# A change to a kernel

A Trainium2 kernel in raw Bass. Each change is traced through the code before it is run; then its result is given, and at the end why.

## The inputs

From the reference program:

~~~python
D_MODEL = 1024
BATCH = 1
SEQ = 1024
DEPTH = 1
DEC_BATCH = 1
DEC_SEQ = 512
PAST_LEN = 128
MIX_WIDTH = D_MODEL
HEAD_DIM = 64
D_FOURIER = MIX_WIDTH // 2
D_LRU = MIX_WIDTH - D_FOURIER
N_FOURIER_HEADS = D_FOURIER // HEAD_DIM
N_LRU_HEADS = D_LRU // HEAD_DIM
D_IN = D_FOURIER + 2 * D_LRU
CONV_WIDTH = 4
CONV_PAD_LEFT = 2
CONV_PAD_RIGHT = CONV_WIDTH - 1 - CONV_PAD_LEFT
LRU_C = 8.0
D_FF = 4 * D_MODEL
N_MOD = 6
EPS = 1e-6
kernel_name = "hybrid_fnet_rglru_adaln_encoder"
_drawn_inputs = setup_inputs
def setup_inputs(seed: int = 0) -> dict:
    key = jax.random.key(seed)
    ks = jax.random.split(key, 24)
    f32 = jnp.float32
    nrm = lambda k, shape, scale: (jax.random.normal(k, shape, f32) * scale).astype(f32)
    a0 = jax.random.uniform(ks[18], (DEPTH, 2, D_LRU), f32, 0.9, 0.999)
    return {
        "x_prompt": nrm(ks[0], (BATCH, SEQ, D_MODEL), 1.0),
        "x_sample": nrm(ks[1], (DEC_BATCH, DEC_SEQ, D_MODEL), 1.0),
        "c_prompt": nrm(ks[2], (BATCH, D_MODEL), 1.0),
        "c_sample": nrm(ks[3], (DEC_BATCH, D_MODEL), 1.0),
        "g_mix": 1.0 + nrm(ks[4], (DEPTH, D_MODEL), 0.02),
        "g_mlp": 1.0 + nrm(ks[5], (DEPTH, D_MODEL), 0.02),
        "w_mod": nrm(ks[6], (DEPTH, D_MODEL, N_MOD * D_MODEL), 0.5 * D_MODEL ** -0.5),
        "b_mod": nrm(ks[7], (DEPTH, N_MOD * D_MODEL), 0.02),
        "w_in": nrm(ks[8], (DEPTH, D_MODEL, D_IN), D_MODEL ** -0.5),
        "w_fourier": nrm(ks[9], (DEPTH, N_FOURIER_HEADS, HEAD_DIM, HEAD_DIM), HEAD_DIM ** -0.5),
        "conv_w": nrm(ks[10], (DEPTH, CONV_WIDTH, D_LRU), 0.5),
        "conv_b": nrm(ks[11], (DEPTH, D_LRU), 0.02),
        "w_rgate": nrm(ks[12], (DEPTH, 2, N_LRU_HEADS, HEAD_DIM, HEAD_DIM), HEAD_DIM ** -0.5),
        "b_rgate": nrm(ks[13], (DEPTH, 2, N_LRU_HEADS, HEAD_DIM), 0.02),
        "w_igate": nrm(ks[14], (DEPTH, 2, N_LRU_HEADS, HEAD_DIM, HEAD_DIM), HEAD_DIM ** -0.5),
        "b_igate": nrm(ks[15], (DEPTH, 2, N_LRU_HEADS, HEAD_DIM), 0.02),
        "lru_lambda": jnp.log(a0) - jnp.log1p(-a0),
        "w_out": nrm(ks[16], (DEPTH, MIX_WIDTH, D_MODEL), MIX_WIDTH ** -0.5),
        "w_ff1": nrm(ks[17], (DEPTH, D_MODEL, D_FF), D_MODEL ** -0.5),
        "w_ff2": nrm(ks[19], (DEPTH, D_FF, D_MODEL), D_FF ** -0.5),
        "g_final": 1.0 + nrm(ks[20], (D_MODEL,), 0.02),
    }
def setup_inputs(seed=0):
    import zlib
    import numpy as np
    out = dict(_drawn_inputs(seed))
    spreads = {}
    factors = {'g_mix': 8.0,
     'g_mlp': 18.057,
     'conv_b': 3.863,
     'b_rgate': 23.038,
     'b_igate': 8.0,
     'g_final': 8.049}
    for name, (base, spread) in spreads.items():
        noise = np.random.default_rng([zlib.crc32(name.encode()), seed]).standard_normal(out[name].shape)
        drawn = base * np.exp(spread * noise) if base else spread * noise
        out[name] = __import__('jax').numpy.asarray(drawn.astype(out[name].dtype))
    for name, factor in factors.items():
        out[name] = (out[name] * factor).astype(out[name].dtype)
    return out
~~~

## The kernel

This version passes the check below. Parts that the changes do not touch are left out, as marked.

~~~python
from contextlib import ExitStack
import numpy as np
import concourse.bass as bass
from concourse import mybir
F32 = mybir.dt.float32
F32R = mybir.dt.float32r
ALU = mybir.AluOpType
ACT = mybir.ActivationFunctionType
AX = mybir.AxisListType
P = 128
CH = 512
SEQS = (1024, 512)
OFFS = (0, 1024)
T = sum(SEQS)
NCH = T // CH
SEQ_OF = (0, 0, 1)
D = 1024
KD = D // P
DF = 512
FT = DF // P
# ... lines 21 to 27 left out
NMOD = 6
NTILE = 3 * FT
TILES = [FT + j // 2 if j % 2 == 0 else 2 * FT + j // 2 for j in range(2 * FT)] + list(range(FT))
PADL, PADR = 2, 1
UPAD = (0, PADL + SEQS[0] + PADR)
UPADW = UPAD[1] + PADL + SEQS[1] + PADR
V_C = 0
V_BMOD = V_C + 2 * KD
V_GMIX = V_BMOD + NMOD * KD
V_GMLP = V_GMIX + KD
V_GFIN = V_GMLP + KD
V_CONVW = V_GFIN + KD
V_CONVB = V_CONVW + 4 * FT
V_BR = V_CONVB + FT
V_BI = V_BR + 2 * FT
V_LAM = V_BI + 2 * FT
NV = V_LAM + 2 * FT
SHIFT1, SCALE1, GATE1, SHIFT2, SCALE2, GATE2 = range(NMOD)
def build_encoder(nc, vec_d, xT_d, w_mod_d, w_in_d, w_gate_d, w_four_d, w_out_d, w_ff1_d, w_ff2_d,
                  dft_head_d, dft_seq_d, yT_d):
    ctx = ExitStack()
    def sem(name):
        return ctx.enter_context(nc.semaphore(name))
    base = (nc.sbuf_base + 31) // 32 * 32
    at = {}
    def place(name, shape, dtype, offset):
        at[name] = offset
        return nc.alloc_sbuf_tensor_at(name, shape, dtype, offset=offset)
    cur = [base]
    def fixed(name, shape, dtype=F32):
        t = place(name, shape, dtype, cur[0])
        cur[0] += (4 * int(np.prod(shape[1:])) + 31) // 32 * 32
        return t
    vec = fixed("vec", [P, NV])
# ... lines 62 to 66 left out
    mod = fixed("mod", [P, NMOD, KD, 2])
    amp1 = fixed("amp1", [P, KD, 2])
    amp2 = fixed("amp2", [P, KD, 2])
# ... lines 70 to 78 stand in the diff
    hi_f = place("hi_f", [P, NCH, FT, CH], F32R, A0)
    lo_f = place("lo_f", [P, NCH, FT, CH], F32R, A0 + HALF)
    hi_r = place("hi_r", [P, NCH, FT, CH], F32R, A0 + 2 * HALF)
    lo_r = place("lo_r", [P, NCH, FT, CH], F32R, A0 + 3 * HALF)
    X0 = A0 + 4 * HALF
    W0 = X0 + 2 * HALF
# ... lines 85 to 89 left out
    rr = place("rr", [P, T], F32, X0)
    ii = place("ii", [P, T], F32, X0 + QT)
    aa = place("aa", [P, T], F32, X0 + 2 * QT)
    qq = place("qq", [P, T], F32, X0 + 3 * QT)
    uc = place("uc", [P, T], F32, X0 + 4 * QT)
    hf = place("hf", [P, T], F32, X0 + 5 * QT)
    uc_hi = place("uc_hi", [P, T], F32R, X0 + 6 * QT)
    uc_lo = place("uc_lo", [P, T], F32R, X0 + 7 * QT)
    yr = place("yr", [P, FT, T], F32, W0)
    u_pad = place("u_pad", [P, UPADW], F32, W0 + HALF)
    s0 = W0 + HALF + (4 * UPADW + 31) // 32 * 32
    mod_raw = place("mod_raw", [P, 2, 2048], F32, s0)
    ab_hi = place("ab_hi", [P, 2, FT, P], F32R, s0)
    ab_lo = place("ab_lo", [P, 2, FT, P], F32R, s0 + 4096)
    a_f32 = place("a_f32", [P, FT, P], F32, s0 + 8192)
# ... lines 105 to 108 left out
    s2 = s1 + 16384
    win_raw = place("win_raw", [P, KD * P], F32, s2)
    s3 = s2 + 4096
    wg_hi = place("wg_hi", [P, 4, P], F32R, s3)
    wg_lo = place("wg_lo", [P, 4, P], F32R, s3 + 2048)
    wg_raw = place("wg_raw", [P, 4 * P], F32, s3 + 4096)
    assert s3 + 6144 <= nc.sbuf_usable_end
    n1_sq = [place(f"n1_sq{i}", [P, CH], F32, W0 + 2048 * i) for i in range(2)]
# ... lines 117 to 140 stand in the diff
    n_acc = place("n_acc", [P, CH], F32, s2 + 2048)
    w1_hi = place("w1_hi", [P, KD, FB], F32R, W0)
    w1_lo = place("w1_lo", [P, KD, FB], F32R, W0 + 8192)
    w2_hi = place("w2_hi", [P, JB, D], F32R, W0 + 16384)
    w2_lo = place("w2_lo", [P, JB, D], F32R, W0 + 24576)
    w12_raw = place("w12_raw", [P, KD * FB], F32, W0 + 32768)
# ... lines 147 to 158 stand in the diff
    silu_c = sem("silu_c")
    lam_exp = sem("lam_exp")
# ... lines 161 to 167 stand in the diff
    amp_set = sem("amp_set")
    lru_ix = sem("lru_ix")
# ... lines 170 to 180 left out
    mod_cols = sem("mod_cols")
    win_hi_done, win_lo_done = sem("win_hi_done"), sem("win_lo_done")
    wg_hi_done, wg_lo_done = sem("wg_hi_done"), sem("wg_lo_done")
    in_mm = sem("in_mm")
    in_evac = sem("in_evac")
    conv_done = sem("conv_done")
    gate_mm = sem("gate_mm")
    gate_sig = sem("gate_sig")
# ... lines 189 to 200 stand in the diff
    eo_mm = sem("eo_mm")
    e_done = sem("e_done")
    eo_done = sem("eo_done")
    tab_hi_done, tab_lo_done = sem("tab_hi_done"), sem("tab_lo_done")
    mixr_hi, mixr_lo = sem("mixr_hi"), sem("mixr_lo")
    mixf_hi, mixf_lo = sem("mixf_hi"), sem("mixf_lo")
    wo_hi_done, wo_lo_done = sem("wo_hi_done"), sem("wo_lo_done")
    out_mm = sem("out_mm")
    out_evac = sem("out_evac")
# ... lines 210 to 215 left out
    y_done = sem("y_done")
    def after(eng, s, value):
# ... lines 218 to 228 stand in the diff
        sp.dma_start(vec[:], vec_d).then_inc(ld_vec, 16)
        for c in range(NCH):
            sp.dma_start(x[:, c, :, :], xT_d[:, c * CH:(c + 1) * CH].rearrange("(k p) n -> p k n", p=P)
# ... lines 232 to 242 left out
        for j in range(NTILE):
# ... lines 244 to 250 left out
                sp.wait_ge(wg_lo_done, f)
                sp.dma_start(wg_raw[:], w_gate_d[f]).then_inc(ld_wg, 16)
# ... lines 253 to 277 stand in the diff
        sp.dma_start(w12_raw[:], w1_src[0]).then_inc(ld_w12, 16)
        sp.wait_ge(w1_lo_done, 1)
        sp.dma_start(w12_raw[:], w2_src[0]).then_inc(ld_w12, 16)
        with sp.Fori(1, NB) as b:
            sp.wait_ge(w2_lo_done, b)
# ... lines 283 to 288 left out
        for c in range(NCH):
            for half in range(2):
                sp.wait_ge(y_done, c * KD + 4 * half + 4)
                rows = yT_d[half * 4 * P:(half + 1) * 4 * P, c * CH:(c + 1) * CH]
                sp.dma_start(rows.rearrange("(k p) n -> p k n", p=P), x[:, c, 4 * half:4 * half + 4, :]
                             ).then_inc(st_y[half], 16)
# ... lines 295 to 297 left out
        for half in range(2):
            sp.wait_ge(st_y[half], n_st[half])
    @block.tensor
    def _(pe):
        def three(out, w_hi, w_lo, v_hi, v_lo, first, last):
            pe.matmul(out, w_lo, v_hi, start=first, stop=False)
            pe.matmul(out, w_hi, v_lo, start=False, stop=False)
            return pe.matmul(out, w_hi, v_hi, start=False, stop=last)
# ... lines 306 to 311 left out
        def mod_step(s):
# ... lines 313 to 316 left out
            for q in range(4):
                m = pe.matmul(bank[MB][32 * q:32 * q + 32, :], c_silu[:, k, :],
                              mod_raw[:, s % 2, q * CH:(q + 1) * CH], start=(k == 0), stop=(k == KD - 1),
                              skip_group_check=True)
            m.then_inc(mod_mm, 1)
# ... lines 322 to 329 stand in the diff
        def in_tile(j, c):
            n = NCH * j + c
            if n >= 4:
                pe.wait_ge(in_evac, n - 3)
            pe.wait_ge(win_lo_done, j + 1)
            for k in range(KD):
                if j == 0:
                    pe.wait_ge(hlo_done, c * KD + k + 1)
# ... lines 338 to 355 stand in the diff
        pe.wait_ge(silu_c, 1)
        for s in range(KD):
            mod_step(s)
        mod_transpose(0)
# ... lines 360 to 377 stand in the diff
        BP, BQ, BS, BE, BO, BT = 0, 1, 2, 3, 4, 5
        def pq(f):
            if f == 0:
                pe.wait_ge(in_evac, NCH * NTILE)
                pe.wait_ge(ab_set, 1)
# ... lines 383 to 400 stand in the diff
            pe.wait_ge(tab_lo_done, 8)
            if f == 0:
                pe.wait_ge(ab_set, 1)
            for t in range(2):
                if f > 0:
                    pe.wait_ge(eo_done, 3 * (f - 1) + 1)
# ... lines 407 to 409 left out
            m.then_inc(eo_mm, 1)
            if f > 0:
                pe.wait_ge(eo_done, 3 * f)
# ... lines 413 to 417 left out
            m.then_inc(eo_mm, 1)
        pq(0)
# ... lines 420 to 425 stand in the diff
                k = FT * (1 - half) + kk
                q = half * KD + d
# ... lines 428 to 436 stand in the diff
            pe.wait_ge(wo_lo_done, KD + d + 1)
            pe.wait_ge(mixf_lo, FT)
            out_half(0, d, 1, d, False, True).then_inc(out_mm, 1)
        pe.wait_ge(mixf_lo, FT * NCH)
        for c in range(1, NCH):
            for d in range(KD):
# ... lines 443 to 445 left out
                out_half(c, d, 1, n % 6, False, True).then_inc(out_mm, 1)
# ... lines 447 to 482 left out
        mlp_block(NB - 1, "norm3")
# ... lines 484 to 494 stand in the diff
                m = n * KD + k
                if first:
# ... lines 497 to 499 left out
                    dst = n1_acc if k == 0 else n1_sq[k % 2]
                else:
# ... lines 502 to 505 left out
                    if k == 0:
                        act.wait_ge(norm_mm, n)
                        if n == NCH:
                            act.wait_ge(wo_lo_done, 16)
# ... lines 510 to 525 left out
        def split_win_hi(j):
            act.wait_ge(ld_win, 16 * (j + 1))
            if j >= 2:
                act.wait_ge(in_mm, NCH * (j - 1))
            act.activation(win_hi[j % 2][:].rearrange("p k m -> p (k m)"), win_raw[:], ACT.Copy
                           ).then_inc(win_hi_done, 1)
        def split_wg_hi(f):
            act.wait_ge(ld_wg, 16 * (f + 1))
            after(act, gate_mm, 4 * NCH * f)
            act.activation(wg_hi[:].rearrange("p g m -> p (g m)"), wg_raw[:], ACT.Copy).then_inc(wg_hi_done, 1)
# ... lines 536 to 544 left out
        def mod_copy(r):
            act.wait_ge(mod_mm, KD * (r + 1))
            if r > 0:
                act.wait_ge(mod_tr, r)
            act.activation(mod_row[:], bank[MB][:], ACT.Copy).then_inc(mod_rows, 1)
# ... lines 550 to 564 left out
        def evac_in(j):
            for c in range(NCH):
                n = NCH * j + c
                act.wait_ge(in_mm, n + 1)
                src = bank[n % 4][:]
                cols = slice(c * CH, (c + 1) * CH)
                if j < 2 * FT and j % 2 == 0:
# ... lines 572 to 574 left out
                    act.activation(u_pad[:, o:o + CH], src, ACT.Copy).then_inc(in_evac, 1)
                elif j < 2 * FT:
                    act.activation(yr[:, j // 2, cols], src, ACT.Gelu_apprx_tanh).then_inc(in_evac, 1)
                else:
# ... lines 579 to 666 stand in the diff
                src = bank[3][:] if s == 0 else bank[5][:, 0:256]
# ... lines 668 to 704 stand in the diff
            for k in range(KD):
                m = n * KD + k
                act.wait_ge(xn_done, m + 1)
                act.activation(n_sq[k % 2][:], n_sq[k % 2][:], ACT.Identity, bias=mod[:, SHIFT2, k, s:s + 1],
                               scale=amp2[:, k, s:s + 1]).then_inc(h_done, 1)
                act.wait_ge(h_done, m + 1)
                act.activation(hi(c, k), n_sq[k % 2][:], ACT.Copy).then_inc(hhi_done, 1)
        def split_w(b, which):
            dst, done, used = ((w1_hi, w1_hi_done, None), (w2_hi, w2_hi_done, None))[which]
            act.wait_ge(ld_w12, 16 * (2 * b + which + 1))
            if isinstance(b, int) and b == 0:
                act.wait_ge(out_mm, (NCH - 1) * KD + 4 if which == 0 else NCH * KD)
# ... lines 717 to 759 left out
    def _(dve):
        own = [0]
        def chain(ins):
            own[0] += 1
            ins.then_inc(dve_own, 1)
            dve.wait_ge(dve_own, own[0])
# ... lines 766 to 779 left out
        def amplitude(dst, g, scale):
            for s in range(2):
                m = dve.scalar_tensor_tensor(dst[:, :, s], mod[:, scale, :, s], 1.0, vec[:, g:g + KD], ALU.add,
                                             ALU.mult)
            m.then_inc(amp_set, 1)
        def mod_columns(r):
            dve.wait_ge(mod_tr, r + 1)
            src = bank[NBK][:].rearrange("p (b i h s) -> p i h b s", b=4, i=2, h=2)
            bm = vec[:, V_BMOD + 2 * r * KD:V_BMOD + 2 * (r + 1) * KD].rearrange("p (i h b) -> p i h b", i=2, h=2)
            dst = mod[:, 2 * r:2 * r + 2, :, :].rearrange("p i (h b) s -> p i h b s", h=2)
            for s in range(2):
                for i in range(2):
                    m = dve.tensor_tensor(dst[:, i, :, :, s], src[:, i, :, :, s], bm[:, i], ALU.add)
            m.then_inc(mod_cols, 1)
            dve.wait_ge(mod_cols, r + 1)
# ... lines 795 to 826 left out
        for c in range(NCH):
            for k in range(KD):
                dve.wait_ge(hhi_done, c * KD + k + 1)
# ... lines 830 to 836 stand in the diff
            for t in range(4):
                for s in range(2):
                    src = u_pad[:, UPAD[s] + t:UPAD[s] + t + SEQS[s]]
                    dst = uc[:, OFFS[s]:OFFS[s] + SEQS[s]]
                    if t == 0:
                        m = dve.tensor_scalar(dst, src, w[0], b, ALU.mult, ALU.add)
# ... lines 843 to 902 stand in the diff
                dve.wait_ge(pq_hi_done, 3 * f + i + 1)
                dve.scalar_tensor_tensor(pq_lo[b][:, i, :], bank[i][:], SEQS[0 if i < 2 else 1] ** -0.5,
                                         pq_hi[b][:, i, :], ALU.mult, ALU.subtract).then_inc(pq_lo_done, 1)
        def unfold(f):
            for s in range(2):
                h = SEQS[s] // 2
                o = OFFS[s]
                dve.wait_ge(e_done, 4 * f + 2 * s + 2)
                dve.wait_ge(eo_mm, 2 * f + s + 1)
                odd = bank[4][:] if s == 0 else bank[5][:, 256:512]
                m = dve.tensor_tensor(yf[:, f, o:o + h], e_sb[s][:, 0:h], odd[:, 0:h], ALU.subtract)
                if s == 0:
                    m = dve.tensor_tensor(yf[:, f, o + 2 * h - 1:o + h:-1], e_sb[s][:, 1:h], odd[:, 1:h], ALU.add)
                    m.then_inc(eo_done, 1)
                else:
                    m.then_inc(eo_done, 1)
# ... lines 919 to 932 stand in the diff
            for f in range(FT):
                dve.wait_ge(mixf_hi, c * FT + f + 1)
                dve.tensor_tensor(lo_f[:, c, f, :], yf[:, f, c * CH:(c + 1) * CH], hi_f[:, c, f, :],
                                  ALU.subtract).then_inc(mixf_lo, 1)
# ... lines 937 to 994 left out
    def _(pool):
# ... lines 996 to 1013 left out
        def split_wg_lo(f):
            pool.wait_ge(wg_hi_done, f + 1)
            pool.tensor_tensor(wg_lo[:].rearrange("p g m -> p (g m)"), wg_raw[:],
                               wg_hi[:].rearrange("p g m -> p (g m)"), ALU.subtract).then_inc(wg_lo_done, 1)
        split_wg_lo(0)
# ... lines 1019 to 1063 stand in the diff
                                       (w2_lo, w2_hi, w2_hi_done, w2_lo_done))[which]
            dst = dst[:].rearrange("p a m -> p (a m)")
            src = src[:].rearrange("p a m -> p (a m)")
            for i in range(4):
                cols = slice(i * CH, (i + 1) * CH)
# ... lines 1069 to 1083 left out
    vec = np.concatenate([columns(v) for v in (
        a["c_prompt"], a["c_sample"], a["b_mod"], a["g_mix"], a["g_mlp"], a["g_final"], a["conv_w"],
        a["conv_b"], a["b_rgate"], a["b_igate"], a["lru_lambda"])], axis=1)
# ... lines 1087 to 1094 left out
    gates = np.stack([block_diagonal(a["w_rgate"][0]), block_diagonal(a["w_igate"][0])], axis=1)
# ... lines 1096 to 1121 left out
~~~

## The check

Each version is built for the chip and then run in the instruction-level simulator with its race detector on. The run must end, and the outputs must be finite and agree with the reference within bounds. A version can fail by a data race, a semaphore race, a deadlock, NaN or inf, wrong values, a read of memory that it has not written, or a refusal by the build. The simulator fills memory that was never written with NaN and refuses most reads of bytes that still belong to an earlier tile.

## Change 1, to the kernel above

~~~diff
--- before.py
+++ after.py
@@ -70,9 +70,9 @@
     eps = fixed("eps", [P, 1])
     decay = fixed("decay", [P, 2, 2 * FT])
     sp = fixed("sp", [P, 6, 2 * FT])
-    edge = fixed("edge", [P, 4])
+    edge = fixed("edge", [P, FT, 4])
     alt = fixed("alt", [P, 2, 2])
-    bias_e = fixed("bias_e", [P, 2, 2])
+    bias_e = fixed("bias_e", [P, FT, 2, 2])
     A0 = cur[0]
     QT = 4 * T
     HALF = FT * QT
@@ -117,24 +117,26 @@
     n1_acc = place("n1_acc", [P, CH], F32, W0 + 4096)
     n1_rstd = place("n1_rstd", [P, CH], F32, W0 + 6144)
     wf_raw = place("wf_raw", [P, FT * P], F32, s3 + 4096)
-    u_f = [place("u_f0", [P, T], F32, s0 + 10240), place("u_f1", [P, T], F32, X0 + 6 * QT),
-           place("u_f2", [P, T], F32, X0 + 7 * QT), place("u_f3", [P, T], F32, W0 + HALF)]
+    u_f = [place("u_f0", [P, T], F32, s0 + 10240), place("u_f1", [P, T], F32, W0 + HALF),
+           place("u_f2", [P, T], F32, X0 + 6 * QT), place("u_f3", [P, T], F32, X0 + 7 * QT)]
     HT = T // 2
     HOFF = (0, SEQS[0] // 2)
-    fold = place("fold", [P, 2, HT], F32, s3)
-    fold_hi = place("fold_hi", [P, 2, HT], F32R, X0 + 4 * QT)
-    fold_lo = place("fold_lo", [P, 2, HT], F32R, X0 + 5 * QT)
+    fold = [place(f"fold{f}", [P, 2, HT], F32, o) for f, o in enumerate((s3, X0 + 3 * QT, s3, s0 + 10240))]
+    fold_at = (X0 + 4 * QT, A0 + 32768)
+    fold_hi = [place(f"fold_hi{i}", [P, 2, HT], F32R, o) for i, o in enumerate(fold_at)]
+    fold_lo = [place(f"fold_lo{i}", [P, 2, HT], F32R, o + QT) for i, o in enumerate(fold_at)]
     tab_hi = place("tab_hi", [P, 2, 4, CH], F32R, A0)
     tab_lo = place("tab_lo", [P, 2, 4, CH], F32R, A0 + 16384)
-    tab_raw = place("tab_raw", [P, 8, CH], F32, A0 + 32768)
+    tab_raw = place("tab_raw", [P, 8, CH], F32, X0)
     pq_at = (s1, W0 + 12288)
     pq_hi = [place(f"pq_hi{i}", [P, 3, CH], F32R, o) for i, o in enumerate(pq_at)]
     pq_lo = [place(f"pq_lo{i}", [P, 3, CH], F32R, o + 6144) for i, o in enumerate(pq_at)]
     e_sb = [place(f"e_sb{i}", [P, CH], F32, s2 + 2048 * i) for i in range(2)]
     yf = place("yf", [P, FT, T], F32, X0)
-    wo_hi = [place(f"wo_hi{q}", [P, FT, P], F32R, W0 + 4096 * q) for q in range(16)]
-    wo_lo = [place(f"wo_lo{q}", [P, FT, P], F32R, W0 + 4096 * q + 2048) for q in range(16)]
-    wo_raw = [place(f"wo_raw{i}", [P, FT * P], F32, s2 + 2048 * i) for i in range(2)]
+    wo_at = [W0 + 4096 * i for i in (0, 1, 2, 6, 7, 8, 9, 10, 11, 12, 13, 14, 15, 3, 4, 5)]
+    wo_hi = [place(f"wo_hi{q}", [P, FT, P], F32R, o) for q, o in enumerate(wo_at)]
+    wo_lo = [place(f"wo_lo{q}", [P, FT, P], F32R, o + 2048) for q, o in enumerate(wo_at)]
+    wo_raw = [place(f"wo_raw{i}", [P, FT * P], F32, s3 + 2048 * i) for i in range(3)]
     tmp = [place(f"tmp{i}", [P, CH], F32, s3 + 2048 * i) for i in range(3)]
     assert s2 >= W0 + 65536
     n_sq = [place("n_sq", [P, CH], F32, s2), tmp[2]]
@@ -147,12 +149,12 @@
     hid_hi = place("hid_hi", [P, NCH, JB, CH], F32R, W0 + 40960)
     hid_lo = place("hid_lo", [P, NCH, JB, CH], F32R, W0 + 40960 + 12288)
     bank = [ctx.enter_context(nc.psum_tensor(f"bank{i}", [P, CH], F32)) for i in range(8)]
-    GB, MB, NBK = (4, 5), 6, 7
+    GB, MB, NBK = (4, 5, 7), 6, 7
     ld_vec, ld_dft, ld_win, ld_wg, ld_wf, ld_tab, ld_w12 = map(
         sem, ("ld_vec", "ld_dft", "ld_win", "ld_wg", "ld_wf", "ld_tab", "ld_w12"))
     ld_x = [sem(f"ld_x{c}") for c in range(NCH)]
     ld_mod = [sem(f"ld_mod{i}") for i in range(2)]
-    ld_wo = [sem(f"ld_wo{i}") for i in range(2)]
+    ld_wo = [sem(f"ld_wo{i}") for i in range(3)]
     st_y = [sem(f"st_y{i}") for i in range(2)]
     const_set = sem("const_set")
     sig_c = sem("sig_c")
@@ -161,7 +163,6 @@
     lam_abs = sem("lam_abs")
     decay_set = sem("decay_set")
     dve_own = sem("dve_own")
-    act_own = sem("act_own")
     pool_own = sem("pool_own")
     sq_done = sem("sq_done")
     sq_read = sem("sq_read")
@@ -189,12 +190,14 @@
     lru_a, lru_t, lru_q = sem("lru_a"), sem("lru_t"), sem("lru_q")
     lru_m2 = sem("lru_m2")
     lru_m = sem("lru_m")
+    lru_scan = sem("lru_scan")
     lru_done = sem("lru_done")
     ab_mm, ab_act, ab_set = sem("ab_mm"), sem("ab_act"), sem("ab_set")
     fold_done = sem("fold_done")
     fold_hi_done, fold_lo_done = sem("fold_hi_done"), sem("fold_lo_done")
     edge_done = sem("edge_done")
     pq_mm = sem("pq_mm")
+    edge_mm = sem("edge_mm")
     pq_hi_done, pq_lo_done = sem("pq_hi_done"), sem("pq_lo_done")
     bias_done = sem("bias_done")
     yf_edge = sem("yf_edge")
@@ -218,11 +221,15 @@
         if not isinstance(value, int) or value > 0:
             eng.wait_ge(s, value)
     NLOAD = NCH * KD
-    def gate_group_after(j):
-        return j - 1 if 1 <= j <= 2 * FT else None
+    def gates_after(j, c):
+        f, r = divmod(NCH * j + c - (2 * NCH - 1), 2 * NCH)
+        return (2 * f + r // 2, r % 2) if 0 <= f < FT and r < 4 else None
     def mod_steps_after(j):
         return range(KD + 2 * j, KD + 2 * j + 2) if j < KD else ()
     LRU_ALL = 2 * FT
+    MIX_ORDER = (2, 3, 0, 1)
+    MOD_AFTER = {(5, 0): 1, (9, 1): 2}
+    AB_AFTER = 2 * FT + 1
     block = ctx.enter_context(nc.Block())
     @block.sync
     def _(sp):
@@ -253,25 +260,23 @@
             if j == 2 * FT - 1:
                 sp.wait_ge(wg_lo_done, FT)
                 sp.dma_start(wf_raw[:], w_four_d).then_inc(ld_wf, 16)
-        sp.wait_ge(in_mm, NCH * NTILE)
+        sp.wait_ge(lru_done, FT)
         sp.dma_start(tab_raw[:], dft_seq_d).then_inc(ld_tab, 16)
         def load_wo(q):
-            if q < 2:
-                sp.wait_ge(eo_done, 3 * FT)
+            if q < 3:
+                sp.wait_ge(fold_lo_done, 3)
             else:
-                sp.wait_ge(wo_lo_done, q - 1)
+                sp.wait_ge(wo_lo_done, q - 2)
             half, d = divmod(q, KD)
             k0 = FT * (1 - half)
-            sp.dma_start(wo_raw[q % 2][:], w_out_d[d, :, k0 * P:(k0 + FT) * P]).then_inc(ld_wo[q % 2], 16)
-        for q in range(10):
+            sp.dma_start(wo_raw[q % 3][:], w_out_d[d, :, k0 * P:(k0 + FT) * P]).then_inc(ld_wo[q % 3], 16)
+        for q in range(16):
             load_wo(q)
         sp.wait_ge(mixf_hi, FT * NCH)
         sp.wait_ge(mixf_lo, FT * NCH)
         for c in range(NCH):
             sp.dma_start(x[:, c, :, :], xT_d[:, c * CH:(c + 1) * CH].rearrange("(k p) n -> p k n", p=P)
                          ).then_inc(ld_x[c], 16)
-        for q in range(10, 16):
-            load_wo(q)
         w1_src = w_ff1_d
         w2_src = w_ff2_d
         sp.wait_ge(out_mm, (NCH - 1) * KD + 2)
@@ -322,8 +327,7 @@
         def mod_transpose(r):
             pe.wait_ge(mod_rows, r + 1)
             pe.wait_ge(sd_done, NCH)
-            if r > 0:
-                pe.wait_ge(mod_cols, r)
+            after(pe, gate_sig, (0, LRU_ALL // 2, LRU_ALL)[r] * 2 * NCH)
             for b in range(4):
                 m = pe.transpose(bank[NBK][:, b * P:(b + 1) * P], mod_row[:, b * P:(b + 1) * P], ident[:])
             m.then_inc(mod_tr, 1)
@@ -338,18 +342,16 @@
                 m = three(bank[n % 4][:], win_hi[j % 2][:, k, :], win_lo[j % 2][:, k, :], hi(c, k), lo(c, k),
                           k == 0, k == KD - 1)
             m.then_inc(in_mm, 1)
-        def gate_group(g):
+        def gates(g, gate):
             f, d = divmod(g, 2)
             pe.wait_ge(wg_lo_done, f + 1)
             pe.wait_ge(conv_done, f + 1)
-            for gate in range(2):
-                for c in range(NCH):
-                    n = (2 * g + gate) * NCH + c
-                    if n >= 2:
-                        pe.wait_ge(gate_sig, n - 1)
-                    cols = slice(c * CH, (c + 1) * CH)
-                    three(bank[GB[n % 2]][:], wg_hi[:, 2 * d + gate, :], wg_lo[:, 2 * d + gate, :],
-                          uc_hi[:, cols], uc_lo[:, cols], True, True).then_inc(gate_mm, 1)
+            pe.wait_ge(mod_cols, 1 if g < LRU_ALL // 2 else 2)
+            for c in range(NCH):
+                after(pe, gate_sig, (2 * g + gate - 1) * NCH + c + 1)
+                cols = slice(c * CH, (c + 1) * CH)
+                three(bank[GB[c]][:], wg_hi[:, 2 * d + gate, :], wg_lo[:, 2 * d + gate, :],
+                      uc_hi[:, cols], uc_lo[:, cols], True, True).then_inc(gate_mm, 1)
         pe.wait_ge(const_set, 4)
         for c in range(NCH):
             norm_sum(c, NBK)
@@ -360,18 +362,16 @@
         for j in range(NTILE):
             for c in range(NCH):
                 in_tile(j, c)
-            g = gate_group_after(j)
-            if g is not None:
-                gate_group(g)
+                if gates_after(j, c):
+                    gates(*gates_after(j, c))
+                if (j, c) in MOD_AFTER:
+                    mod_transpose(MOD_AFTER[j, c])
             for s in mod_steps_after(j):
                 mod_step(s)
-                if s % KD == KD - 1:
-                    mod_transpose(s // KD)
-            if j == 2 * FT:
+            if j == AB_AFTER:
                 pe.wait_ge(ld_dft, 16)
                 pe.wait_ge(ld_wf, 16)
-                pe.wait_ge(mod_cols, 3)
-                pe.wait_ge(gate_sig, 2 * NCH * (gate_group_after(j) + 1))
+                pe.wait_ge(gate_sig, 2 * NCH * LRU_ALL)
                 for t in range(2):
                     m = pe.matmul(bank[GB[t]][:], dft_head[:, t, :], wf_raw[:], start=True, stop=True)
                 m.then_inc(ab_mm, 1)
@@ -383,18 +383,20 @@
                 pe.wait_ge(mod_cols, 3)
             else:
                 pe.wait_ge(pq_lo_done, 3 * f)
-                pe.wait_ge(yf_edge, f)
             pe.wait_ge(fold_lo_done, f + 1)
             for t in range(2):
                 for s in range(2):
                     for n in range(SEQS[s] // 2 // P):
                         cols = slice(HOFF[s] + n * P, HOFF[s] + (n + 1) * P)
                         out = (bank[t] if s == 0 else bank[BS])[:, (n + 2 * s * t) * P:(n + 2 * s * t + 1) * P]
-                        m = three(out, fold_hi[:, t, cols], fold_lo[:, t, cols],
+                        m = three(out, fold_hi[f % 2][:, t, cols], fold_lo[f % 2][:, t, cols],
                                   ab_hi[:, t, f, :], ab_lo[:, t, f, :], True, True)
                 m.then_inc(pq_mm, 1)
-            pe.wait_ge(edge_done, f + 1)
-            pe.matmul(bank[NBK][:, 0:4], a_f32[:, f, :], edge[:], start=True, stop=True).then_inc(pq_mm, 1)
+        def edge_products():
+            pe.wait_ge(edge_done, FT)
+            for f in range(FT):
+                m = pe.matmul(bank[NBK][:, 4 * f:4 * f + 4], a_f32[:, f, :], edge[:, f, :], start=True, stop=True)
+            m.then_inc(edge_mm, 1)
         def eo(f):
             b = f % 2
             pe.wait_ge(pq_lo_done, 3 * f + 3)
@@ -420,6 +422,8 @@
         for f in range(FT):
             if f + 1 < FT:
                 pq(f + 1)
+            if f == 0:
+                edge_products()
             eo(f)
         def out_half(c, d, half, b, first, last):
             for kk in range(FT):
@@ -428,9 +432,12 @@
                 m = three(bank[b][:], wo_hi[q][:, kk, :], wo_lo[q][:, kk, :], hi(c, k), lo(c, k),
                           first and kk == 0, last and kk == FT - 1)
             return m
-        pe.wait_ge(eo_done, 3 * FT)
         pe.wait_ge(mixr_lo, FT * NCH)
         for d in range(KD):
+            if d == BE:
+                pe.wait_ge(eo_done, 3 * FT)
+            if d == NBK:
+                pe.wait_ge(yf_edge, 1)
             pe.wait_ge(wo_lo_done, d + 1)
             out_half(0, d, 0, d, True, False)
         for d in range(KD):
@@ -484,11 +491,6 @@
         norm_sum(3 * NCH - 1, NBK)
     @block.scalar
     def _(act):
-        own = [0]
-        def chain(ins):
-            own[0] += 1
-            ins.then_inc(act_own, 1)
-            act.wait_ge(act_own, own[0])
         def squares(n, c):
             first = n < NCH
             for k in range(KD):
@@ -579,88 +581,109 @@
                     f = j - 2 * FT
                     if f == 0:
                         act.wait_ge(mod_mm, 3 * KD)
-                    if f in (1, 2):
+                    if f == 1:
+                        act.wait_ge(conv_done, FT)
+                    if f > 1:
                         act.wait_ge(gate_mm, 2 * NCH * LRU_ALL)
-                    if f == 3:
-                        act.wait_ge(conv_done, FT)
                     act.activation(u_f[f][:, cols], src, ACT.Copy).then_inc(in_evac, 1)
-        def lru_group(g):
+                if c == 1 and 0 < j < NTILE - 1:
+                    split_win_hi(j + 1)
+                if gates_after(j, c):
+                    g, gate = gates_after(j, c)
+                    gate_sigmoids(g, gate)
+                    if gate == 1:
+                        lru_coefficients(g)
+                        if g % 2 == 0:
+                            lru_sqrt(g)
+                        elif g // 2 + 1 < FT:
+                            split_wg_hi(g // 2 + 1)
+                elif n >= 2 * NCH and gates_after(*divmod(n - 1, NCH)):
+                    lru_sqrt(gates_after(*divmod(n - 1, NCH))[0])
+                if (j, c) in ((4, 0), (8, 0)):
+                    mod_copy(j // 4)
+        def gate_sigmoids(g, gate):
             f, d = divmod(g, 2)
-            after(act, lru_done, g)
-            for gate, (dst, col) in enumerate(((rr, V_BR), (ii, V_BI))):
-                for c in range(NCH):
-                    n = (2 * g + gate) * NCH + c
-                    act.wait_ge(gate_mm, n + 1)
-                    b = vec[:, col + d * FT + f:col + d * FT + f + 1]
-                    act.activation(dst[:, c * CH:(c + 1) * CH], bank[GB[n % 2]][:], ACT.Sigmoid, bias=b
-                                   ).then_inc(gate_sig, 1)
+            dst, col = ((rr, V_BR), (ii, V_BI))[gate]
+            after(act, (lru_m2, lru_scan)[gate], g)
+            for c in range(NCH):
+                act.wait_ge(gate_mm, (2 * g + gate) * NCH + c + 1)
+                b = vec[:, col + d * FT + f:col + d * FT + f + 1]
+                act.activation(dst[:, c * CH:(c + 1) * CH], bank[GB[c]][:], ACT.Sigmoid, bias=b
+                               ).then_inc(gate_sig, 1)
+        def lru_coefficients(g):
+            f, d = divmod(g, 2)
             act.wait_ge(gate_sig, (2 * g + 1) * NCH)
             act.wait_ge(decay_set, 1)
             w = d * FT + f
             act.activation(aa[:], rr[:], ACT.Exp, scale=decay[:, 0, w:w + 1]).then_inc(lru_a, 1)
             act.wait_ge(lru_a, g + 1)
             act.activation(rr[:], rr[:], ACT.Tanh, scale=decay[:, 1, w:w + 1]).then_inc(lru_t, 1)
+            after(act, lru_done, f)
             act.activation(qq[:], aa[:], ACT.Square).then_inc(lru_q, 1)
+        def lru_sqrt(g):
             act.wait_ge(lru_m2, g + 1)
             act.activation(qq[:], qq[:], ACT.Sqrt).then_inc(lru_m, 1)
+        def fold_split_hi(f):
+            act.wait_ge(fold_done, f + 1)
+            if f > 1:
+                act.wait_ge(pq_mm, 2 * (f - 1))
+            elif f == 1:
+                act.wait_ge(in_mm, NCH * NTILE)
+            else:
+                act.wait_ge(lru_done, FT)
+            act.activation(fold_hi[f % 2][:].rearrange("p t n -> p (t n)"),
+                           fold[f][:].rearrange("p t n -> p (t n)"), ACT.Copy).then_inc(fold_hi_done, 1)
         for j in range(NTILE):
-            if j + 1 < NTILE and j > 0:
-                split_win_hi(j + 1)
-            if j % 2 == 1 and 0 < (j + 1) // 2 < FT:
-                pass
             evac_in(j)
-            g = gate_group_after(j)
-            if g is not None:
-                lru_group(g)
-                if g % 2 == 1 and g // 2 + 1 < FT:
-                    split_wg_hi(g // 2 + 1)
-            if j == 3:
-                mod_copy(1)
-            if j == 7:
-                mod_copy(2)
-            if j == 2 * FT:
+            if j == NTILE - 2:
+                fold_split_hi(0)
+            if j == AB_AFTER:
                 act.wait_ge(ab_mm, 1)
                 act.activation(a_f32[:].rearrange("p f m -> p (f m)"), bank[GB[0]][:], ACT.Copy)
                 act.activation(ab_hi[:, 0].rearrange("p f m -> p (f m)"), bank[GB[0]][:], ACT.Copy)
                 act.activation(ab_hi[:, 1].rearrange("p f m -> p (f m)"), bank[GB[1]][:], ACT.Copy
                                ).then_inc(ab_act, 1)
-        def fold_split_hi(f):
-            act.wait_ge(fold_done, f + 1)
-            if f > 0:
-                act.wait_ge(pq_mm, 3 * (f - 1) + 2)
-            else:
-                act.wait_ge(lru_done, LRU_ALL)
-            act.activation(fold_hi[:].rearrange("p t n -> p (t n)"), fold[:].rearrange("p t n -> p (t n)"),
-                           ACT.Copy).then_inc(fold_hi_done, 1)
+        def split_wo_hi(q):
+            act.wait_ge(ld_wo[q % 3], 16 * (q // 3 + 1))
+            if q == 0:
+                act.wait_ge(mixr_lo, FT * NCH)
+                act.wait_ge(fold_done, 2)
+            elif q == 4:
+                act.wait_ge(pq_mm, 2 * FT)
+                act.wait_ge(fold_lo_done, FT)
+            elif q == 9:
+                act.wait_ge(eo_mm, 2 * (FT - 1))
+            elif q == 13:
+                act.wait_ge(eo_mm, 2 * FT)
+            act.activation(wo_hi[q][:].rearrange("p k m -> p (k m)"), wo_raw[q % 3][:], ACT.Copy
+                           ).then_inc(wo_hi_done, 1)
         def pq_split_hi(f):
             b = f % 2
             if f == 0:
                 act.wait_ge(in_mm, NCH * NTILE)
             elif f == 1:
-                act.wait_ge(mixr_hi, FT * NCH)
-                act.wait_ge(mixr_lo, FT * NCH)
+                act.wait_ge(mixr_lo, FT * NCH // 2)
             else:
                 act.wait_ge(eo_mm, 2 * (f - 1))
-            act.wait_ge(pq_mm, 3 * f + 2)
+            act.wait_ge(pq_mm, 2 * f + 2)
             for i in range(3):
                 act.activation(pq_hi[b][:, i, :], bank[i][:], ACT.Copy,
                                scale=SEQS[0 if i < 2 else 1] ** -0.5).then_inc(pq_hi_done, 1)
-        def edge_out(f):
-            act.wait_ge(pq_mm, 3 * f + 3)
-            if f > 0:
-                act.wait_ge(e_done, 4 * f)
+        def edge_out():
+            act.wait_ge(edge_mm, 1)
+            src = bank[NBK][:, 0:4 * FT].rearrange("p (f e) -> p f e", e=4)
             for s in range(2):
-                norm = SEQS[s] ** -0.5
                 for sign in range(2):
-                    act.activation(bias_e[:, s, sign:sign + 1], bank[NBK][:, 2 * s:2 * s + 1], ACT.Copy,
-                                   scale=norm * (1 - 2 * sign)).then_inc(bias_done, 1)
+                    m = act.activation(bias_e[:, :, s, sign], src[:, :, 2 * s], ACT.Copy,
+                                       scale=SEQS[s] ** -0.5 * (1 - 2 * sign))
+            m.then_inc(bias_done, 1)
+            act.wait_ge(tab_lo_done, 8)
             for s in range(2):
-                k = OFFS[s] + SEQS[s] // 2
-                m = act.activation(yf[:, f, k:k + 1], bank[NBK][:, 2 * s + 1:2 * s + 2], ACT.Copy,
+                m = act.activation(yf[:, :, OFFS[s] + SEQS[s] // 2], src[:, :, 2 * s + 1], ACT.Copy,
                                    scale=SEQS[s] ** -0.5)
             m.then_inc(yf_edge, 1)
         def copy_e(f):
-            act.wait_ge(bias_done, 4 * (f + 1))
+            act.wait_ge(bias_done, 1)
             for s in range(2):
                 act.wait_ge(eo_mm, 2 * f + s + 1)
                 after(act, eo_done, 3 * (f - 1) + 1 + 2 * s)
@@ -668,37 +691,32 @@
                 h = SEQS[s] // 2
                 for sign in range(2):
                     act.activation(e_sb[s][:, sign:h:2], src[:, sign::2], ACT.Identity,
-                                   bias=bias_e[:, s, sign:sign + 1]).then_inc(e_done, 1)
-        fold_split_hi(0)
+                                   bias=bias_e[:, f, s, sign:sign + 1]).then_inc(e_done, 1)
+        fold_split_hi(1)
+        act.wait_ge(ld_tab, 16)
         act.wait_ge(in_mm, NCH * NTILE)
-        for f in range(FT):
-            for c in range(NCH):
-                act.activation(hi_r[:, c, f, :], yr[:, f, c * CH:(c + 1) * CH], ACT.Copy).then_inc(mixr_hi, 1)
-        pq_split_hi(0)
-        edge_out(0)
-        act.wait_ge(ld_tab, 16)
         for i in range(8):
             act.activation(tab_hi[:, i // 4, i % 4, :], tab_raw[:, i, :], ACT.Copy).then_inc(tab_hi_done, 1)
+        pq_split_hi(0)
         for f in range(FT):
+            if f + 2 < FT:
+                fold_split_hi(f + 2)
             if f + 1 < FT:
-                fold_split_hi(f + 1)
                 pq_split_hi(f + 1)
+            if f == 0:
+                edge_out()
+            if f == FT - 1:
+                for q in range(9, 13):
+                    split_wo_hi(q)
             copy_e(f)
-            if f + 1 < FT:
-                edge_out(f + 1)
-        def split_wo_hi(q):
-            act.wait_ge(ld_wo[q % 2], 16 * (q // 2 + 1))
-            act.activation(wo_hi[q][:].rearrange("p k m -> p (k m)"), wo_raw[q % 2][:], ACT.Copy
-                           ).then_inc(wo_hi_done, 1)
+            if f in (1, 2):
+                for q in range(4 * (f - 1), 4 + 5 * (f - 1)):
+                    split_wo_hi(q)
         act.wait_ge(eo_done, 3 * FT)
-        split_wo_hi(0)
-        split_wo_hi(1)
         for c in range(NCH):
             for f in range(FT):
                 act.activation(hi_f[:, c, f, :], yf[:, f, c * CH:(c + 1) * CH], ACT.Copy).then_inc(mixf_hi, 1)
-            for q in range(4 * c + 2, 4 * c + 6):
-                split_wo_hi(q)
-        for q in range(14, 16):
+        for q in range(13, 16):
             split_wo_hi(q)
         def modulate(n, c):
             s = SEQ_OF[c]
@@ -830,7 +848,7 @@
                 dve.tensor_tensor(lo(c, k), x[:, c, k, :], hi(c, k), ALU.subtract).then_inc(hlo_done, 1)
         def conv(f):
             dve.wait_ge(in_evac, NCH * (2 * f + 1))
-            after(dve, lru_done, 2 * f)
+            after(dve, lru_ix, 2 * f)
             after(dve, gate_mm, 4 * NCH * f)
             w = [vec[:, V_CONVW + t * FT + f:V_CONVW + t * FT + f + 1] for t in range(4)]
             b = vec[:, V_CONVB + f:V_CONVB + f + 1]
@@ -843,60 +861,90 @@
                     else:
                         m = dve.scalar_tensor_tensor(dst, src, w[t], dst, ALU.mult, ALU.add)
                 chain(m)
+        def conv_split():
             chain(dve.tensor_copy(uc_hi[:], uc[:]))
             dve.tensor_tensor(uc_lo[:], uc[:], uc_hi[:], ALU.subtract).then_inc(conv_done, 1)
-        def lru_group(g):
-            f, d = divmod(g, 2)
+        def lru_input(g):
             dve.wait_ge(gate_sig, 2 * NCH * (g + 1))
             dve.tensor_tensor(ii[:], ii[:], uc[:], ALU.mult).then_inc(lru_ix, 1)
+        def lru_root(g):
             dve.wait_ge(lru_q, g + 1)
             chain(dve.scalar_tensor_tensor(qq[:], qq[:], 1.0, rr[:], ALU.add, ALU.mult))
             dve.tensor_scalar(qq[:], qq[:], 0.0, None, ALU.max).then_inc(lru_m2, 1)
+        def lru_group(g):
+            f, d = divmod(g, 2)
             dve.wait_ge(lru_m, g + 1)
             dve.wait_ge(lru_ix, g + 1)
             chain(dve.tensor_tensor(ii[:], ii[:], qq[:], ALU.mult))
-            dst = (hf, rr)[d]
+            dst = (hf, qq)[d]
             for s in range(2):
                 o, e = OFFS[s], OFFS[s] + SEQS[s]
                 cols = slice(o, e) if d == 0 else slice(e - 1, o - 1 if o else None, -1)
                 m = dve.tensor_tensor_scan(dst[:, cols], aa[:, cols], ii[:, cols], 0.0, ALU.mult, ALU.add)
-            if d == 0:
-                m.then_inc(lru_done, 1)
-            else:
-                chain(m)
-                chain(dve.tensor_tensor(hf[:], hf[:], rr[:], ALU.add))
+            m.then_inc(lru_scan, 1)
+            if d == 1:
+                dve.wait_ge(lru_scan, g + 1)
+                chain(dve.tensor_tensor(hf[:], hf[:], qq[:], ALU.add))
                 dve.wait_ge(in_evac, NCH * (2 * f + 2))
                 dve.tensor_tensor(yr[:, f, :], yr[:, f, :], hf[:], ALU.mult).then_inc(lru_done, 1)
-                dve.wait_ge(lru_done, g + 1)
-        for j in range(NTILE):
-            g = gate_group_after(j)
-            if g is not None:
-                lru_group(g)
-            if j % 2 == 0 and j < 2 * FT:
-                conv(j // 2)
-            if j == 3:
+                dve.wait_ge(lru_done, f + 1)
+        conv(0)
+        conv_split()
+        for g in range(LRU_ALL):
+            lru_input(g)
+            following = g % 2 == 1 and g // 2 + 1 < FT
+            if following:
+                conv(g // 2 + 1)
+            lru_root(g)
+            if following:
+                conv_split()
+            if g == 3:
                 mod_columns(1)
-            if j == 7:
-                mod_columns(2)
-                amplitude(amp2, V_GMLP, SCALE2)
-            if j == 2 * FT:
-                dve.wait_ge(ab_act, 1)
-                for t in range(2):
-                    m = dve.tensor_tensor(ab_lo[:, t].rearrange("p f m -> p (f m)"), bank[GB[t]][:],
-                                          ab_hi[:, t].rearrange("p f m -> p (f m)"), ALU.subtract)
-                m.then_inc(ab_set, 1)
+            lru_group(g)
+        mod_columns(2)
+        amplitude(amp2, V_GMLP, SCALE2)
+        dve.wait_ge(ab_act, 1)
+        for t in range(2):
+            m = dve.tensor_tensor(ab_lo[:, t].rearrange("p f m -> p (f m)"), bank[GB[t]][:],
+                                  ab_hi[:, t].rearrange("p f m -> p (f m)"), ALU.subtract)
+        m.then_inc(ab_set, 1)
         def edges(f):
             dve.wait_ge(in_evac, NCH * (2 * FT + f + 1))
-            if f > 0:
-                dve.wait_ge(pq_mm, 3 * f)
             for s in range(2):
                 u = u_f[f][:, OFFS[s]:OFFS[s] + SEQS[s]]
-                dve.tensor_copy(edge[:, 2 * s:2 * s + 1], u[:, SEQS[s] // 2:SEQS[s] // 2 + 1])
+                dve.tensor_copy(edge[:, f, 2 * s:2 * s + 1], u[:, SEQS[s] // 2:SEQS[s] // 2 + 1])
                 m = dve.tensor_reduce(alt[:, s, :], u.rearrange("p (n t) -> p t n", t=2), AX.X, ALU.add)
             chain(m)
             for s in range(2):
-                m = dve.tensor_tensor(edge[:, 2 * s + 1:2 * s + 2], alt[:, s, 0:1], alt[:, s, 1:2], ALU.subtract)
+                m = dve.tensor_tensor(edge[:, f, 2 * s + 1:2 * s + 2], alt[:, s, 0:1], alt[:, s, 1:2], ALU.subtract)
             m.then_inc(edge_done, 1)
+            dve.wait_ge(edge_done, f + 1)
+        def make_fold(f):
+            if f == 0:
+                dve.wait_ge(gate_mm, 2 * NCH * LRU_ALL)
+                dve.wait_ge(ab_mm, 1)
+            elif f == 2:
+                dve.wait_ge(fold_lo_done, 1)
+            elif f == 3:
+                dve.wait_ge(fold_done, 1)
+            for s in range(2):
+                h, o, fo = SEQS[s] // 2, OFFS[s], HOFF[s]
+                u = u_f[f]
+                mirror = u[:, o + 2 * h - 1:o + h:-1]
+                dve.tensor_tensor(fold[f][:, 0, fo + 1:fo + h], u[:, o + 1:o + h], mirror, ALU.add)
+                dve.tensor_tensor(fold[f][:, 1, fo + 1:fo + h], u[:, o + 1:o + h], mirror, ALU.subtract)
+                dve.tensor_copy(fold[f][:, 0, fo:fo + 1], u[:, o:o + 1])
+                m = dve.memset(fold[f][:, 1, fo:fo + 1], 0.0)
+            m.then_inc(fold_done, 1)
+        def fold_split_lo(f):
+            dve.wait_ge(fold_hi_done, f + 1)
+            dve.tensor_tensor(fold_lo[f % 2][:].rearrange("p t n -> p (t n)"),
+                              fold[f][:].rearrange("p t n -> p (t n)"),
+                              fold_hi[f % 2][:].rearrange("p t n -> p (t n)"), ALU.subtract).then_inc(fold_lo_done, 1)
+        def mix_split_hi(tiles):
+            for f in tiles:
+                for c in range(NCH):
+                    dve.tensor_copy(hi_r[:, c, f, :], yr[:, f, c * CH:(c + 1) * CH]).then_inc(mixr_hi, 1)
         def pq_split_lo(f):
             b = f % 2
             for i in range(3):
@@ -919,14 +967,27 @@
                     dve.tensor_tensor(yf[:, f, o + 2 * h - 1:o + h:-1], e_sb[s][:, 1:h], odd[:, 1:h], ALU.add
                                       ).then_inc(eo_done, 1)
         edges(0)
-        pq_split_lo(0)
+        make_fold(0)
+        edges(1)
+        make_fold(1)
+        fold_split_lo(0)
+        edges(2)
+        make_fold(2)
+        dve.wait_ge(in_mm, NCH * NTILE)
+        mix_split_hi(MIX_ORDER[:2])
+        fold_split_lo(1)
         for i in range(8):
             dve.wait_ge(tab_hi_done, i + 1)
             dve.tensor_tensor(tab_lo[:, i // 4, i % 4, :], tab_raw[:, i, :], tab_hi[:, i // 4, i % 4, :],
                               ALU.subtract).then_inc(tab_lo_done, 1)
+        pq_split_lo(0)
+        mix_split_hi(MIX_ORDER[2:])
+        edges(3)
+        make_fold(3)
         for f in range(FT):
+            if f + 2 < FT:
+                fold_split_lo(f + 2)
             if f + 1 < FT:
-                edges(f + 1)
                 pq_split_lo(f + 1)
             unfold(f)
         for c in range(NCH):
@@ -1019,45 +1080,15 @@
         for j in range(NTILE):
             if j + 1 < NTILE and j > 0:
                 split_win_lo(j + 1)
-            g = gate_group_after(j)
-            if g is not None and g % 2 == 1 and g // 2 + 1 < FT:
-                split_wg_lo(g // 2 + 1)
-        def make_fold(f):
-            pool.wait_ge(in_evac, NCH * (2 * FT + f + 1))
-            if f == 0:
-                pool.wait_ge(gate_mm, 2 * NCH * LRU_ALL)
-                pool.wait_ge(ab_mm, 1)
-            else:
-                pool.wait_ge(fold_lo_done, f)
-            for s in range(2):
-                h, o, fo = SEQS[s] // 2, OFFS[s], HOFF[s]
-                u = u_f[f]
-                mirror = u[:, o + 2 * h - 1:o + h:-1]
-                pool.tensor_tensor(fold[:, 0, fo + 1:fo + h], u[:, o + 1:o + h], mirror, ALU.add)
-                pool.tensor_tensor(fold[:, 1, fo + 1:fo + h], u[:, o + 1:o + h], mirror, ALU.subtract)
-                pool.tensor_copy(fold[:, 0, fo:fo + 1], u[:, o:o + 1])
-                m = pool.memset(fold[:, 1, fo:fo + 1], 0.0)
-            m.then_inc(fold_done, 1)
-        def fold_split_lo(f):
-            pool.wait_ge(fold_hi_done, f + 1)
-            pool.tensor_tensor(fold_lo[:].rearrange("p t n -> p (t n)"), fold[:].rearrange("p t n -> p (t n)"),
-                               fold_hi[:].rearrange("p t n -> p (t n)"), ALU.subtract).then_inc(fold_lo_done, 1)
-        make_fold(0)
-        fold_split_lo(0)
-        for f in range(FT):
-            for c in range(NCH):
-                pool.wait_ge(mixr_hi, f * NCH + c + 1)
-                pool.tensor_tensor(lo_r[:, c, f, :], yr[:, f, c * CH:(c + 1) * CH], hi_r[:, c, f, :],
-                                   ALU.subtract).then_inc(mixr_lo, 1)
-            if f == 0:
-                make_fold(1)
-        for f in range(1, FT):
-            fold_split_lo(f)
-            if f + 1 < FT:
-                make_fold(f + 1)
+            if j % 2 == 0 and 0 < j < 2 * FT:
+                split_wg_lo(j // 2)
+        for i, (f, c) in enumerate((f, c) for f in MIX_ORDER for c in range(NCH)):
+            pool.wait_ge(mixr_hi, i + 1)
+            pool.tensor_tensor(lo_r[:, c, f, :], yr[:, f, c * CH:(c + 1) * CH], hi_r[:, c, f, :],
+                               ALU.subtract).then_inc(mixr_lo, 1)
         for q in range(16):
             pool.wait_ge(wo_hi_done, q + 1)
-            pool.tensor_tensor(wo_lo[q][:].rearrange("p k m -> p (k m)"), wo_raw[q % 2][:],
+            pool.tensor_tensor(wo_lo[q][:].rearrange("p k m -> p (k m)"), wo_raw[q % 3][:],
                                wo_hi[q][:].rearrange("p k m -> p (k m)"), ALU.subtract).then_inc(wo_lo_done, 1)
         def split_w(b, which):
             dst, src, hi_done, done = ((w1_lo, w1_hi, w1_hi_done, w1_lo_done),
~~~

### Trace

1. Hunks, in order.
- `edge` and `bias_e` gain an FT axis.
- `u_f1..3` rotate. `fold` becomes four placements and `fold_hi/lo` two slots. `tab_raw` moves to X0. `wo_at` permutes the 16 `wo` slots. `wo_raw` becomes three buffers at s3.
- `GB` becomes banks (4, 5, 7). `ld_wo` gets three entries, `act_own` goes, and `lru_scan` and `edge_mm` are new.
- Gates are scheduled per (j, c) by `gates_after`. `MOD_AFTER`, `AB_AFTER` and `MIX_ORDER` are new.
- SP: the table load waits on `lru_done`, and all 16 `wo` loads come before the x reload.
- PE: `gates`, `edge_products`, and new waits at d == BE and d == NBK.
- ACT: LRU, fold and `wo` splits are reordered.
- DVE: takes `make_fold`, `fold_split_lo` and `mix_split_hi` from Pool. Pool keeps the low parts.

2. Gate schedule. With n = 3j+c, `divmod(n - 5, 6)` gives gates at n = 5..8, 11..14, 17..20 and 23..26. At n = 8, ACT runs `gate_sigmoids(1, 1)`, which waits `lru_scan` 1. That needs `lru_sqrt(0)`, issued at n = 6. `lru_sqrt(1)` runs at n = 9 and needs `lru_root(1)`, which sits behind `conv(1)`, which waits `in_evac` 9, and the evacuation of n = 8 has already supplied that. The last trip, n = 26, puts `lru_sqrt(7)` at n = 27. No cycle appears.

3. LRU buffers. Could `qq` be rewritten while the d = 1 scan output lives there? `after(act, lru_done, f)` precedes the Square, and `lru_scan` g guards `ii` and `aa`. `rr` is guarded by `lru_m2`. `uc` is rewritten only after `lru_ix` 2f, and `uc_hi` only after `gate_mm` 12f. All are ordered.

4. Bank 7. `mod_transpose(1)` at n = 15 waits `gate_sig` 24, and gates for g ≥ 4 wait `mod_cols` 2. `mod_transpose(2)` waits `gate_sig` 48. `edge_products` follows `pq(0)`, which waits `mod_cols` 3. PE matmuls complete in program order, so bank 7 is clean. Its four `start=True` groups use disjoint columns and accumulate nothing. The Trainium skill's PSUM page says `first_mm` clears bits, not data, so the earlier columns survive.

5. Folds. `fold[0]` at s3 waits `gate_mm` 48 and `ab_mm`. `fold[2]` reuses it after `fold_lo_done` 1. `fold[3]` lies on `u_f[0]` after `fold_done` 1. `fold_hi[1]` at A0+32768 waits `in_mm` 36. Slot reuse at f = 2 and 3 waits `pq_mm` 2 and 4. `fold[1]` lies under `yf[3]`, whose first writer `edge_out` waits `tab_lo_done` 8, and the tables come after `fold_split_lo(1)` on DVE. These close.

6. Placement of the `wo` splits. Slot i is W0+4096i. The map is q0..2 to i0..2, q3..12 to i6..15, q13..15 to i3..5. `pq_hi[1]`/`pq_lo[1]` occupy W0+12288..24576, which is i3..5, and q == 13 waits `eo_mm` 8. q == 0 waits all of `mixr_lo` and `fold_done` 2, covering `yr` and `u_f1`. q == 4 waits `pq_mm` 8 and `fold_lo_done` 4, covering `ab`, `a_f32` and `fold[3]`. q == 9 waits `eo_mm` 6 for the first pq slot. On the writing side the permutation is protected.

7. What later overwrites those slots? `w12_raw` is at W0+32768. `w1_hi` spans 8192 bytes for KD*FB floats, so `w12_raw` also takes 8192 bytes: W0+32768..40960, slots i8 and i9. Its first load is behind `sp.wait_ge(out_mm, (NCH - 1) * KD + 2)`, which is out_mm 18, a context line that the diff leaves unchanged.

8. Does out_mm 18 still free i8 and i9? Under the old layout they held q = 8 and 9, meaning half 1 with d = 0 and 1. Their last use is c = 2, d = 0 and 1, products 17 and 18, so 18 was exactly enough. Now `wo_at` position 5 is 8 and position 6 is 9, so the slots hold q = 5 and 6: half 0, d = 5 and 6. The `for c in range(1, NCH)` loop reads them last at c = 2, d = 5 and 6, products 22 and 23. The half-0 call there is in a left-out line, but the printed half-1 call passes first = False, so a starting half with q = d is needed. The DMA into `w12_raw` may start after product 18, and nothing orders it against PE's reads of `wo_hi[5]`, `wo_lo[5]`, `wo_hi[6]` and `wo_lo[6]`.

9. Could another wait on SP close it? The statements before it wait `mixf_hi`, `mixf_lo`, `wo_lo_done` and counts of earlier phases. None of them follows out_mm 18, so none can cover products 22 and 23.

10. A second site with the same cause. `split_w` for b = 0, which = 0 waits `out_mm` 20. `w1_hi` and `w1_lo` cover W0..16384, slots i0..3. Formerly these were q0..3, last used by product 20. Now i3, which is the upper half of `w1_lo`, holds q13: half 1, d = 5, read at product 22 by the printed `out_half(c, d, 1, n % 6, False, True)`. Pool's own waits are partly left out, so this site is supporting evidence.

11. Other places. `tmp` overlays the new `wo_raw` at s3, but the uses of `tmp` in the output stage are left out, so nothing is concluded there. `load_wo` reuses buffer q%3 after `wo_lo_done` q-2, which frees q-3. Output banks 0..2 follow eo(3), which waits `pq_lo_done` 12. Banks 3..5 wait `eo_done` 12 and bank 7 waits `yf_edge`.

12. Weighing. The earlier phases look ordered and free of deadlock. The `wo` permutation was matched to its writers but not to the MLP weight staging that follows, whose out_mm thresholds encode the old slot order. The unordered pair is fixed by the semaphore values on every schedule: a DMA write of `w12_raw` against PE reads of `wo` 5 and 6. The forecast is that the race detector reports a data race there; wrong values would follow only if it stayed silent.

Verdict before the run: it fails with a data race (chance of passing: 5 in 100).

### Result

The version failed with a data race.

~~~text
RaceCondition: Single-core race (core 0)
READ(wo_lo5_140) without proper synchronization with prior op WRITE(w12_raw_163) that updates ld_w12 to 16, but this READ only waited on ld_w12 >= 0. The prior op is SDMA packets on HWDGE queue of SP (qSPDynamicHW) engines 0,1,2,3,4,5,6,7,8,9,10,11,12,13,14,15 (#66 on engine 0).
Prior Instruction I-292 :  SP DMACopy wait:S[out_mm]>=18 out=[dt.float32@w12_raw_163_set:[[2048, 128], [1, 2048]]] in=[dt.float32@in_w_ff1_set:[[2048, 128], [1, 2048]]] queue=qSPDynamicHW mode=Copy oob_is_err=True cce_op=AluOpType.bypass single_packet=False ant_dge_precooked=True  update:S[ld_w12]+=16
Current Instruction I-2556 :  PE Matmult wait:S[out_evac]>=16 out=[dt.float32@bank1_set:[[512, 128], [1, 512]]] in=[dt.float32r@hi_r_66_set+4096:[[6144, 128], [1, 512]], dt.float32r@wo_lo5_140_set:[[512, 128], [1, 128]]] start_tensor_calc=True stop_tensor_calc=False tile_size=(128, 128) tile_position=(0, 0) 
~~~

## Trying a fix

Steps 7, 8 and 10 found it: SP's load into `w12_raw_163`, released by `out_mm` 18, is unordered with PE's read of `wo_lo5_140`. A repair must give slots 8 and 9 to q8 and q9, and slot 3 to a matrix last read by product 20, here q11, keeping the MLP thresholds.

~~~diff
--- before.py
+++ after.py
@@ -134,5 +134,5 @@
     e_sb = [place(f"e_sb{i}", [P, CH], F32, s2 + 2048 * i) for i in range(2)]
     yf = place("yf", [P, FT, T], F32, X0)
-    wo_at = [W0 + 4096 * i for i in (0, 1, 2, 6, 7, 8, 9, 10, 11, 12, 13, 14, 15, 3, 4, 5)]
+    wo_at = [W0 + 4096 * i for i in (0, 1, 2, 6, 7, 10, 11, 12, 8, 9, 13, 3, 14, 4, 5, 15)]
     wo_hi = [place(f"wo_hi{q}", [P, FT, P], F32R, o) for q, o in enumerate(wo_at)]
     wo_lo = [place(f"wo_lo{q}", [P, FT, P], F32R, o + 2048) for q, o in enumerate(wo_at)]
@@ -652,7 +652,7 @@
                 act.wait_ge(pq_mm, 2 * FT)
                 act.wait_ge(fold_lo_done, FT)
-            elif q == 9:
+            elif q == 7:
                 act.wait_ge(eo_mm, 2 * (FT - 1))
-            elif q == 13:
+            elif q == 11:
                 act.wait_ge(eo_mm, 2 * FT)
             act.activation(wo_hi[q][:].rearrange("p k m -> p (k m)"), wo_raw[q % 3][:], ACT.Copy
~~~

Slots 8 and 9 are now last read by products 17 and 18, slots 0 to 3 by product 20 at the latest. Slot 12 comes into use at q7, after `eo_mm` 6, which `copy_e(2)` already awaited. Slot 3 comes at q11, after `eo_mm` 8; `eo(3)` needs only `eo_done` 9 and `pq_lo_done` 12, both available without `copy_e(3)`, so no cycle appears. The left-out uses of `tmp` over the new `wo_raw` remain the main risk. Chance of passing: 80 in 100.

The patched version passed the check.

The run confirms that the new slot order, with both thresholds unchanged, passes the check; the patched version was not run on a chip. The patch cures the fault. It gives up the overlap of splits 11 and 12 with `eo(3)`. The forecast's "needs only" is too narrow: `eo` also has `pe.wait_ge(tab_lo_done, 8)`, met well before. No run tested moving slot 3 alone. The patch's "must" is too strict: with the thresholds kept, slots 8 and 9 need matrices last read by product 18, which `wo` 0 and 1 are as well, though the waits before their writes would then have to move. Step 10 found a different pair, not the one named there. Raising the thresholds in SP and `split_w` is the other place to mend; no run tested it.

## Why change 1 failed

The rule is that a buffer may be overwritten only by a write that is ordered after all its reads have finished, for example through a wait that covers the last reader or a chain of such waits. It follows from the engines running independently, with only semaphores to order one against another.

In the passing kernel slots 8 and 9 held `wo` 8 and 9, last read by products 17 and 18, so the threshold was exact. The change put `wo` 5 and 6 there, last read by products 22 and 23, and left the threshold at 18. A chip is exposed too: the Trainium skill's architecture overview calls unsynchronised access a real hazard. No run on a chip shows whether the weights would come out corrupted.

The trace in hindsight. Step 1 is wrong on one point that does not bear on the fault: DVE takes the `hi_r` copies of `mix_split_hi` from ACT, where the removed lines are `act.activation(hi_r[:, c, f, :], ...)`, and not from Pool. Steps 7 and 8 decided the case. Step 8's half-0 read rested on a left-out line; the message settles it with a starting matmul on `wo_lo5`.

Step 7 inferred 8192 bytes from the placement of `w1_lo`, and the message's 2048 floats agree.

Step 10's second site is not in the message and rests partly on left-out Pool lines. In the patched version slot 3 holds `wo` 11, last read by product 20, which the wait in `split_w` covers.

Step 11's doubt about `tmp` over `wo_raw` raised no report in the patched version.

To carry over. When a change permutes which weights sit in which slots, take every buffer that is later written over those bytes, recompute the last read of the weights now under it, and check that the waits before its first write cover that read, whether or not the diff touches them.
